# A change to a kernel

A Trainium2 kernel in raw Bass. Each change is traced through the code before it is run; then its result is given, and at the end why.

## The inputs

From the reference program:

~~~python
D_MODEL = 1024
BATCH = 1
SEQ = 512
DEPTH = 1
N_META = 16
BLOCK = 128
N_PAD = BLOCK - N_META
HG_HEADS = 4
HG_DK = 128
HG_DV = 128
HG_WIDTH = HG_HEADS * HG_DK
AT_QHEADS = 8
AT_KVHEADS = 2
AT_GROUP = AT_QHEADS // AT_KVHEADS
AT_HDIM = 64
AT_WIDTH = AT_QHEADS * AT_HDIM
AT_KV_WIDTH = AT_KVHEADS * AT_HDIM
WINDOW = 128
IN_COLS = 4 * HG_WIDTH + AT_WIDTH + 2 * AT_KV_WIDTH + 2 * D_MODEL
PK_HEADS = 8
N_KEYS = 128
N_EXPERTS = N_KEYS * N_KEYS
D_QUERY = 256
D_HALF = D_QUERY // 2
TOPK = 16
TOK_BLOCK = 256
EPS = 1e-6
kernel_name = "hybrid_hgrn2_swa_sink_peer_block"
_drawn_inputs = setup_inputs
def setup_inputs(seed: int = 0) -> dict:
    key = jax.random.key(seed)
    ks = jax.random.split(key, 17)
    f32 = jnp.float32
    nrm = lambda k, shape, s: jax.random.normal(k, shape, f32) * s
    return {
        "x": nrm(ks[0], (BATCH, SEQ, D_MODEL), 1.0),
        "meta_tokens": nrm(ks[1], (N_META, D_MODEL), 1.0),
        "mix_norm_g": 1.0 + nrm(ks[2], (DEPTH, D_MODEL), 0.02),
        "w_in": nrm(ks[3], (DEPTH, D_MODEL, IN_COLS), D_MODEL ** -0.5),
        "b_gate": nrm(ks[4], (DEPTH, 2 * D_MODEL), 0.02),
        "hg_lb_logits": nrm(ks[5], (DEPTH + 1, HG_WIDTH), 0.1),
        "hg_norm_g": 1.0 + nrm(ks[6], (DEPTH, HG_HEADS * HG_DV), 0.02),
        "attn_sinks": nrm(ks[7], (DEPTH, AT_QHEADS), 0.5),
        "w_branch_hg": nrm(ks[8], (DEPTH, HG_HEADS * HG_DV, D_MODEL), (HG_HEADS * HG_DV) ** -0.5),
        "w_branch_attn": nrm(ks[9], (DEPTH, AT_WIDTH, D_MODEL), AT_WIDTH ** -0.5),
        "w_out": nrm(ks[10], (DEPTH, D_MODEL, D_MODEL), D_MODEL ** -0.5),
        "ffn_norm_g": 1.0 + nrm(ks[11], (DEPTH, D_MODEL), 0.02),
        "peer_w_q": nrm(ks[12], (DEPTH, D_MODEL, PK_HEADS * D_QUERY), D_MODEL ** -0.5),
        "peer_subkeys": nrm(ks[13], (DEPTH, PK_HEADS, 2, N_KEYS, D_HALF), D_HALF ** -0.5),
        "peer_u": nrm(ks[14], (DEPTH, N_EXPERTS, D_MODEL), D_MODEL ** -0.5),
        "peer_v": nrm(ks[15], (DEPTH, N_EXPERTS, D_MODEL), 0.5),
        "final_norm_g": 1.0 + nrm(ks[16], (D_MODEL,), 0.02),
    }
def setup_inputs(seed=0):
    import zlib
    import numpy as np
    out = dict(_drawn_inputs(seed))
    spreads = {}
    factors = {'b_gate': 4.14, 'hg_norm_g': 2.715, 'attn_sinks': 61.629, 'final_norm_g': 8.19}
    for name, (base, spread) in spreads.items():
        noise = np.random.default_rng([zlib.crc32(name.encode()), seed]).standard_normal(out[name].shape)
        drawn = base * np.exp(spread * noise) if base else spread * noise
        out[name] = __import__('jax').numpy.asarray(drawn.astype(out[name].dtype))
    for name, factor in factors.items():
        out[name] = (out[name] * factor).astype(out[name].dtype)
    return out
~~~

## The kernel

This version passes the check below. Parts that the changes do not touch are left out, as marked.

~~~python
from contextlib import ExitStack
import concourse.bass as bass
from concourse import mybir
F32 = mybir.dt.float32
F32R = mybir.dt.float32r
U32 = mybir.dt.uint32
BF16 = mybir.dt.bfloat16
ALU = mybir.AluOpType
ACT = mybir.ActivationFunctionType
AX_X = mybir.AxisListType.X
P = 128
D = 1024
DC = D // P
TOK = 512
TT = TOK // P
# ... lines 16 to 31 left out
RH = 8
RS = 2 * RH
NK = 128
TOP = 16
PAIRS = [TOP // (a + 1) for a in range(TOP)]
STARTS = [sum(PAIRS[:a]) for a in range(TOP)]
CAND = sum(PAIRS)
LOWEST = -3.0e38
# ... lines 40 to 50 left out
DENSE = TOK - P
DTILES = TT - 1
GRP = 4
NGRP = NK // GRP
GT = 32
NPIECE = DENSE // GT
BATCH = 8
PB = GT // BATCH
EXTRA = 2 * GT
XP = EXTRA // GT
UCOLS = DENSE - EXTRA
UP = UCOLS // GT
QUAD = P // GT
PIECES = [*range(XP, NPIECE), *range(XP)]
NBATCH = DENSE // BATCH
# ... lines 66 to 78 stand in the diff
SLOTS = 4
ITEMS_FIRST = SLOTS
DOTS = 32
FIN_LOAD = NK - 13
FIN_AT = NK - 6
GATES_TURN = 24
GATES_HG = 24
GATES_MID = 8
GATES_AHEAD = 3
# ... lines 88 to 109 left out
SPLIT = (("hi", "hi"), ("hi", "lo"), ("lo", "hi"))
def need(eng, semaphore, value):
    if not (isinstance(value, int) and value <= 0):
        eng.wait_ge(semaphore, value)
def pair_done(p):
    return p + 1 + p // 4
def meta_done(tt):
    return 5 * tt + 5
def gates_before(n):
    return GATES_TURN + TT * GATES_HG + GATES_MID + min(GATES_AT, GATES_AT * n // (HEADS + 1))
# ... lines 120 to 128 stand in the diff
def blocks_filled(batches):
    return U_TOP + filled(batches) // PRODUCTS
def batches_ahead(n):
    return next(b for b in range(NBATCH + 1) if filled(b) >= PRODUCTS * (n - U_TOP))
def batch_tokens(batch):
    return (EXTRA + batch * BATCH) % DENSE
class Chain:
    def __init__(self, eng, sem):
        self.eng, self.sem, self.count = eng, sem, 0
    def mark(self, ins):
        ins.then_inc(self.sem, 1)
        self.count += 1
        return self.count
    def done(self, ins):
        self.eng.wait_ge(self.sem, self.mark(ins))
    def until(self, count):
        self.eng.wait_ge(self.sem, count)
def build(nc, xT, x, params, sinks, ffn_g, final_g, wstream, uT, u, v, gates_dram, acc_dram, out):
    ctx = ExitStack()
    with ctx:
        BASE = 16512
        def at(name, shape, dt, offset):
            return nc.alloc_sbuf_tensor_at(name, shape, dt, offset=BASE + offset)
        def sem(name):
            return ctx.enter_context(nc.semaphore(name))
        LOW, C, A, B, Z, G0, RING, E, X = -8192, 0, 8192, 41984, 58880, 104960, 137728, 163328, 180224
# ... lines 155 to 227 left out
        q2 = {k: at("q2" + k, [P, 2, TOK], F32R, A + i * 4096) for i, k in enumerate(("hi", "lo"))}
        score = at("score", [P, 2, TT, NK], F32, A + 8192)
        scut = at("scut", [P, 2, TT, NK], F32, A + 12288)
        top_v = at("top_v", [P, TT, RS, TOP], F32, A + 16384)
        top_i = at("top_i", [P, TT, RS, TOP], U32, A + 20480)
        top_f = at("top_f", [P, TT, RS, TOP], F32, A + 24576)
        step_f = at("step_f", [P, TT, RS, TOP], F32, A + 28672)
        cand = at("cand", [P, TT * RH, CAND], F32, A + 32768)
        ccut = at("ccut", [P, TT * RH, CAND], F32, A + 39168)
        best = at("best", [P, TT, RH, TOP], F32, E + 4096)
# ... lines 238 to 247 stand in the diff
        tot = at("tot", [P, 2, TT * RH], F32, E + 49152)
        gidx = at("gidx", [P, P], U32, C + 3456)
        dots = at("dots", [P, P], F32, C + 3968)
        pick_w = at("pick_w", [P, P], F32, C + 4480)
        col_g = at("col_g", [P, DENSE], F32, C + 4992)
        hot_w = at("hot_w", [P, 2, 2, BATCH // 2, NK, 2], BF16, 52224)
        hot_l = at("hot_l", [P, 2, 2, BATCH // 2, NK, 2], BF16, E + 4096)
        lanes = at("lanes", [P, NK, 2], BF16, C + 1536)
        ident_w = at("ident_w", [P, P], BF16, C + 2560)
        tab_ji = at("tab_ji", [P, 2, TT - 1, P], BF16, E + 10240)
        tab_g = at("tab_g", [P, 3, TT - 1, P], BF16, E + 4096)
# ... lines 259 to 269 left out
        dots_x = at("dots_x", [P, EXTRA], F32, 60416 + 15 * UCOLS * 4 + XP * D * 4)
        pick_x = at("pick_x", [P, P], F32, E + 13696)
        ynat_x = at("ynat_x", [P, XP, D], F32, 60416 + 15 * UCOLS * 4)
# ... lines 273 to 277 left out
        rows = [at(f"rows{s}", [P, D], F32, E + o) for s, o in enumerate((32768, 45056, 36864, 40960))]
# ... lines 279 to 315 left out
        ps = ctx.enter_context(nc.psum_tensor("ps", [P, 8, 512], F32))
# ... lines 317 to 325 left out
        S = {n: sem(n) for n in names.split()}
        w_in, g_store, u_in, v_in, gm_in = ([sem(f"{n}{k}") for k in range(2)] for n in ("w_in", "g_store", "u_in", "v_in", "gm_in"))
        row_in = [sem(f"row_in{s}") for s in range(SLOTS)]
        xt_in = [sem(f"xt_in{c}") for c in range(DC)]
        block = ctx.enter_context(nc.Block())
        def head_rows(s):
            return slice(s * HD, (s + 1) * HD)
        words = [ps[:, bank, :].bitcast(BF16) for bank in (2, 3)]
        ji_words, hm_words = (words[k][:, 0:2 * DENSE].rearrange("p (a t) -> p a t", a=2) for k in range(2))
# ... lines 335 to 347 stand in the diff
                sp.dma_start(xt[:, c, :], xT[:, c, :]).then_inc(xt_in[c], 16)
            def load_piece(k, own, landed):
                sp.dma_start(raw[:, k, own], wstream[k, :, own]).then_inc(landed, 16)
            load_x(0)
            load_piece(1, FIRST, S["early_in1"])
# ... lines 353 to 361 left out
            sp.dma_start(sink[:], sinks.to_broadcast([P, AQ])).then_inc(S["sink_in"], 16)
# ... lines 363 to 382 left out
            def next_gates(g, half):
                need(sp, S["prod_ok"], (g - 1) * GRP)
                own = slice(half * NPIECE // 2, (half + 1) * NPIECE // 2)
                sp.dma_start(gmat[:, g % 2, own].rearrange("p c i t -> p (c i t)"),
                             gates_dram[g, :, own.start * GRP * GT:own.stop * GRP * GT]).then_inc(gm_in[g % 2], 16)
# ... lines 388 to 409 left out
            for m in range(NK):
# ... lines 411 to 423 left out
                if m == FIN_LOAD:
                    sp.wait_ge(S["u_mm"], NK)
                    sp.wait_ge(S["prod_ok"], LAG + HOLE_STORES[-1] + 1)
                    sp.dma_start(fin_g[:], final_g.to_broadcast([P, D])).then_inc(S["fin_in"], 16)
# ... lines 428 to 434 left out
        def _(pool):
# ... lines 436 to 454 left out
            def split_lo(n, k, dst):
                pool.wait_ge(S["w_hi"], n + 1)
                pool.tensor_tensor(dst["lo"], raw[:, k, :], dst["hi"].bitcast(F32), ALU.subtract).then_inc(S["w_lo"], 1)
            def spread_lo(n, k):
                pool.wait_ge(S["w_hi"], n + 1)
                pool.tensor_tensor(spaced(k, "lo"), loaded(k), spaced(k, "hi").bitcast(F32), ALU.subtract).then_inc(S["w_lo"], 1)
# ... lines 461 to 476 left out
            for k in range(4):
# ... lines 478 to 481 left out
                pool.tensor_tensor(own, own, rstd[:].unsqueeze(1), ALU.mult).then_inc(S["z_out"], 1)
# ... lines 483 to 503 left out
            def score_sum(r):
# ... lines 505 to 507 left out
                pool.tensor_tensor(score[:, r % 2], own[:, :, 0, :], own[:, :, 1, :], ALU.add).then_inc(S["s_out"], 1)
# ... lines 509 to 513 left out
            def u_split(n, rows_done=0):
                pool.wait_ge(S["u_hi"], n + 1)
                need(pool, S["item_ok"], rows_done)
                pool.tensor_tensor(u_weights("lo", n, False), uraw[:, n % 2, :], u_weights("hi", n, False).bitcast(F32),
                                   ALU.subtract).then_inc(S["u_lo"], 1)
            def gather_x(q):
                need(pool, S["item_ok"], q - SLOTS + 1)
                pool.indirect_dma_start(out=rows[q % SLOTS][:], out_offset=None, in_=u,
                                        in_offset=bass.IndirectOffsetOnAxis(ap=gidx_x[:, q:q + 1], axis=0)
                                        ).then_inc(row_in[q % SLOTS], 16)
            u_split(0)
# ... lines 525 to 538 stand in the diff
                if n == 5:
                    pool.wait_ge(S["topf_ok"], 1)
                    pool.tensor_copy(step_f[:, :, :, 0:1], top_f[:, :, :, 0:1]).then_inc(S["step_ok"], 1)
                if n in (6, 7):
                    own = slice((n - 6) * TT // 2, (n - 5) * TT // 2)
                    pool.tensor_tensor(step_f[:, own, :, 1:TOP], top_f[:, own, :, 1:TOP], top_f[:, own, :, 0:TOP - 1],
                                       ALU.subtract).then_inc(S["step_ok"], 1)
                u_split(n)
            def gather(q):
                n = EXTRA + q
                need(pool, S["item_ok"], n - SLOTS + 1)
# ... lines 550 to 556 stand in the diff
                    if ahead < EXTRA:
                        gather_x(ahead)
                    else:
                        need(pool, S["gidx_ok"], EXTRA + 1 - ahead)
                        gather(ahead - EXTRA)
                    ahead += 1
                if n == U_TOP + U_FILL:
                    pool.wait_ge(S["wx_ok"], 1)
                u_split(n, extra_before(beside))
            assert ahead == EXTRA + SLOTS
# ... lines 567 to 572 left out
        def _(act):
            def split_hi(n, k, dst=None):
# ... lines 575 to 579 left out
                if isinstance(n, int) and n >= T_BRANCH:
                    act.activation(w["hi"][:, k, 0:D] if dst is None else dst, raw[:, k, :], ACT.Copy).then_inc(S["w_hi"], 1)
                else:
                    act.activation(spaced(k, "hi"), loaded(k), ACT.Copy).then_inc(S["w_hi"], 1)
# ... lines 584 to 589 left out
            def piece_hi(k, own, landed, ready):
                act.wait_ge(landed, 16)
                act.activation(w["hi"][:, k, own], raw[:, k, own], ACT.Copy).then_inc(S[ready], 1)
            act.wait_ge(S["par_in"], 16)
            for c in range(DC):
                act.wait_ge(xt_in[c], 16)
                act.activation(y["hi"][:, SLOT[c], 0:LEN], xt[:, c, :], ACT.Copy, scale=mix_g[:, c:c + 1]).then_inc(S["yhi_ok"], 1)
# ... lines 597 to 606 left out
            for c in range(DC):
                if c == SQUARES_FIRST:
                    act.wait_ge(S["w_used"], 1)
                    split_hi(2, 0)
                    act.activation(spans(zm[:, 0]), ps[:, 0:2, 0:SPAN], ACT.Copy).then_inc(S["z_copied"], 1)
                act.activation(xsq[:, c, :], xt[:, c, :], ACT.Square).then_inc(S["xsq_ok"], 1)
            act.wait_ge(S["w_used"], 2)
            act.activation(spans(zm[:, 1]), ps[:, 4:6, 0:SPAN], ACT.Copy).then_inc(S["z_copied"], 1)
# ... lines 615 to 618 left out
            act.activation(lbw[:, 3:5], lbw[:, 1:3], ACT.Exp).then_inc(S["lb_exp"], 1)
            def z_pair(it, dst, shift, meta, slots=range(2)):
                for k in slots:
# ... lines 622 to 626 left out
                    else:
                        act.activation(dst[:, own, :], ps[:, 4 * k:4 * k + 1, :], ACT.Copy).then_inc(S["z_copied"], 1)
# ... lines 629 to 632 left out
            def gate_out(t):
                act.wait_ge(S["w_used"], T_GATE + t + 1)
                act.activation(gates[:, t, :], ps[:, 2 + t % 2, :], ACT.Copy).then_inc(S["gate_copied"], 1)
# ... lines 636 to 643 left out
            def keys_hi(s):
# ... lines 645 to 648 left out
                for half in range(2):
                    dst = key_raw[head_rows(half), s].rearrange("p (i x) -> p i x", x=CUR)
                    act.activation(dst[:, :, META:CUR], own, ACT.Copy)
                    act.activation(dst[:, :, 0:META], first, ACT.Copy).then_inc(S["key_split"], 1)
                act.wait_ge(S["key_split"], 3 * s + 2)
                act.activation(key_hi[:, s], key_raw[:, s], ACT.Copy).then_inc(S["key_split"], 1)
# ... lines 655 to 659 left out
            def queries_hi(tt):
                need(act, S["asc_mm"], 4 * (tt - 1))
                for s in range(2):
                    kv = head_rows(s)
                    act.activation(query[kv, tt % 2, s], aq_z[kv, :, tt * P:(tt + 1) * P], ACT.Copy).then_inc(S["query_hi"], 1)
# ... lines 665 to 669 left out
            for tt in range(TT):
# ... lines 671 to 674 left out
                for r in range(PER):
                    c = tt * PER + r
                    act.activation(o_sq[:, r, :], ps[:, tt % 2, r * P:(r + 1) * P], ACT.Square,
                                   accum_out=o_stat[:, 0, c:c + 1]).then_inc(S["o_sum"], 1)
# ... lines 679 to 689 left out
            def exponentials(p):
# ... lines 691 to 693 left out
                for s in range(2):
                    act.activation(atp[:, p % 2, s, lo:KEYS + 1], atsc[:, p % 4, s, lo:KEYS + 1], ACT.Exp, bias=atstat[:, 0, s:s + 1],
                                   accum_out=atstat[:, 1, s:s + 1]).then_inc(S["aexp"], 1)
# ... lines 697 to 742 left out
            act.dma_start(ffn_row[:], ffn_g.to_broadcast([P, D])).then_inc(S["ffn_in"], 16)
            for c in range(DC):
# ... lines 745 to 750 left out
                act.activation(m["hi"][:, c, :], mtmp[:, c % 2, 0, :], ACT.Copy).then_inc(S["m_hi"], 1)
            def split_keys(k):
                split_hi(T_KEYS + k, k, keys["hi"][:, k * RH:(k + 1) * RH, :].rearrange("p r n -> p (r n)"))
            def mean_square(tt):
                act.wait_ge(S["acc_ok"], 2 * tt + 2)
                act.activation(ysq[:, tt % 2, :], acc[:, tt, :], ACT.Square,
                               accum_out=rowstat[:, 0, tt:tt + 1]).then_inc(S["ss_ok"], 1)
# ... lines 758 to 779 left out
            for x_ in range(XP):
                for g in range(QUAD):
                    act.dma_start(ynat_x[g * GT:(g + 1) * GT, x_, :], ynat[x_ * GT:(x_ + 1) * GT, 1, :]).then_inc(S["ynx_in"], 16)
# ... lines 783 to 789 left out
            def u_split(n, k):
# ... lines 791 to 795 left out
                act.activation(u_weights("hi", n, n >= LAG), u_raw(n, k), ACT.Copy).then_inc(S["u_hi"], 1)
            for n in range(RS + 1):
# ... lines 798 to 800 left out
                if n < RS:
                    act.wait_ge(S["w_used"], T_KEYS + n + 1)
                    need(act, S["s_mm"], n - 1)
                    act.activation(q2["hi"][:, n % 2, :], ps[:, n % 2, :], ACT.Copy).then_inc(S["q_hi"], 1)
                    if T_WQ + n + 2 < N_TILES:
                        split_hi(T_WQ + n + 2, n % 2)
                if n >= 1:
                    act.wait_ge(S["s_mm"], n)
                    need(act, S["s_out"], n - 2)
                    bank = 2 + (n - 1) % 2 * 2
                    act.activation(halfscore[:, (n - 1) % 2].rearrange("p (b t) a n -> p b (t a n)", b=2), ps[:, bank:bank + 2, :],
                                   ACT.Copy).then_inc(S["s_half"], 1)
# ... lines 813 to 825 left out
            def squares(tt):
                rows_ = ps[:, 2 * tt:2 * tt + 2, :].rearrange("p b d -> p (b d)") if tt else acc[:, 0, :]
                act.activation(fin_sq[:], rows_, ACT.Square, accum_out=rowstat[:, 0, tt:tt + 1]).then_inc(S["fss_ok"], 1)
# ... lines 829 to 832 left out
            def v_split(m):
                act.wait_ge(v_in[m % 2], m // 2 * 16 + 16)
                need(act, S["v_mm"], m - 1)
                act.activation(vw["hi"][:, m % 2, :], vraw[:, m % 2, :], ACT.Copy).then_inc(S["v_hi"], 1)
            def weight_hi(m):
                act.wait_ge(S["prod_ok"], m + 1)
                need(act, S["v_mm"], m - 1)
                act.activation(act_w["hi"][:, m % 2, :], prod[:, m % 2, :], ACT.Copy).then_inc(S["aw_hi"], 1)
            for n in range(U_TOP):
# ... lines 842 to 860 stand in the diff
            def gates_out(batch):
                o, s = batch // PB, batch % PB
                c = PIECES[o]
                for q in range(2):
                    act.wait_ge(S["g_mm"], 2 * batch + q + 1)
                    if s == q == 0:
                        need(act, g_store[o % 2], o // 2 * 16)
                    t = s * BATCH + q * 4
                    act.activation(piece[o % 2][:, :, t:t + 4].rearrange("p i t -> p t i"),
                                   ps[:, 4 + batch % 2 * 2 + q, :].rearrange("p (t i) -> p t i", t=4), ACT.Copy
# ... lines 871 to 884 left out
            for batch in range(NBATCH):
                for n in range(blocks_filled(max(batch - 1, 0)), blocks_filled(batch)):
                    block_done(n)
                if batch == NMAIN - 4:
                    act.wait_ge(S["item_ok"], EXTRA)
# ... lines 890 to 905 left out
            for vb in range(NK):
# ... lines 907 to 914 left out
                if vb - 1 in summed:
                    c = summed.index(vb - 1)
                    act.wait_ge(S["item_ok"], EXTRA + DOTS * (c + 1))
                    act.activation(dots[:, c * DOTS:(c + 1) * DOTS], dots[:, c * DOTS:(c + 1) * DOTS], ACT.Gelu
                                     ).then_inc(S["dots_gelu"], 1)
                if vb == FIN_AT:
                    act.wait_ge(S["item_ok"], EXTRA + ITEMS)
# ... lines 922 to 942 left out
        def _(dve):
# ... lines 944 to 1134 left out
            def attention_lo(tt):
                own = slice(tt * P, (tt + 1) * P)
                dve.wait_ge(S["oat_hi"], tt + 1)
                dve.tensor_tensor(oat["lo"][:, :, own], ps[:, tt % 2, :].rearrange("p (c t) -> p c t", c=4),
                                  oat["hi"][:, :, own].bitcast(F32), ALU.subtract).then_inc(S["oat_ok"], 1)
            dve.wait_ge(S["consts"], 1)
            for i in range(HEADS):
# ... lines 1142 to 1153 left out
                if i in HG_LO:
                    h = HG_LO.index(i)
                    dve.wait_ge(S["ohg_hi"], h + 1)
                    dve.tensor_tensor(ohg["lo"][:, h, :], o_hg[:, h, :], ohg["hi"][:, h, :].bitcast(F32),
                                      ALU.subtract).then_inc(S["ohg_ok"], 1)
# ... lines 1159 to 1161 left out
            for c in range(DC):
# ... lines 1163 to 1168 left out
                dve.tensor_tensor(mtmp[:, s, 0, :], mtmp[:, s, 0, :], mtmp[:, s, 1, :], ALU.add).then_inc(S["br_f"], 1)
                dve.wait_ge(S["m_hi"], c + 1)
                dve.tensor_tensor(m["lo"][:, c, :], mtmp[:, s, 0, :], m["hi"][:, c, :].bitcast(F32),
                                  ALU.subtract).then_inc(S["m_ok"], 1)
            dve.wait_ge(S["w_lo"], T_OUT + HELD[0] - 1)
            for c in range(HELD[0] - 1, DC):
                hi, lo = (held[c][p][:] for p in ("hi", "lo")) if c in HELD else (w[p][:, c % 2, 0:D] for p in ("hi", "lo"))
                dve.wait_ge(S["w_hi"], T_OUT + c + 1)
                dve.tensor_tensor(lo, raw[:, c % 2, :], hi.bitcast(F32), ALU.subtract).then_inc(S["w_lo"], 1)
            dve.wait_ge(S["acc_in"], 16 * TT)
            dve.wait_ge(S["ffn_in"], 16)
            def turned_lo(tt):
                for n in (2 * tt, 2 * tt + 1):
                    dve.wait_ge(S["ht_hi"], n + 1)
                    dve.tensor_tensor(turned_hT("lo", n), ps[:, n, :].rearrange("p (c t) -> p c t", c=4),
                                      turned_hT("hi", n).bitcast(F32), ALU.subtract).then_inc(S["ht_ok"], 1)
            for tt in range(TT):
                for n in (2 * tt, 2 * tt + 1):
# ... lines 1187 to 1191 left out
                    dve.tensor_tensor(own, own, ps[:, n, :], ALU.add).then_inc(S["acc_ok"], 1)
# ... lines 1193 to 1217 left out
            for n in range(RS + 1):
                if n < RS:
                    dve.wait_ge(S["q_hi"], n + 1)
                    dve.tensor_tensor(q2["lo"][:, n % 2, :], ps[:, n % 2, :], q2["hi"][:, n % 2, :].bitcast(F32),
                                      ALU.subtract).then_inc(S["q_ok"], 1)
# ... lines 1223 to 1226 left out
            while a < TOP:
                same = PAIRS.count(PAIRS[a])
                wide = PAIRS[a]
                dst = cand[:, :, STARTS[a]:STARTS[a] + same * wide].rearrange("p n (a b) -> p n a b", b=wide)
                ins = dve.tensor_tensor(dst, tv[:, :, 0, a:a + same].unsqueeze(3).to_broadcast([P, TT * RH, same, wide]),
                                        tv[:, :, 1, 0:wide].unsqueeze(2).to_broadcast([P, TT * RH, same, wide]), ALU.add)
                a += same
# ... lines 1234 to 1290 stand in the diff
            for x_ in range(XP):
                for g in range(QUAD):
                    ins = dve.scalar_tensor_tensor(out=gidx_x[g * GT:(g + 1) * GT, x_ * GT:(x_ + 1) * GT], in0=tile1(ei, x_, g),
                                                   scalar=float(NK), in1=tile1(ej, x_, g), op0=ALU.mult, op1=ALU.add)
# ... lines 1295 to 1300 stand in the diff
                                  ALU.subtract).then_inc(S["u_lo"], 1)
            def v_split(m):
                dve.wait_ge(S["v_hi"], m + 1)
                dve.tensor_tensor(vw["lo"][:, m % 2, :], vraw[:, m % 2, :], vw["hi"][:, m % 2, :].bitcast(F32),
                                  ALU.subtract).then_inc(S["v_lo"], 1)
            def weigh(m):
# ... lines 1307 to 1312 left out
                need(dve, S["aw_ok"], m - 1)
                own = tokens_in_pieces(prod[:, m % 2, :])
                dve.tensor_copy(own[:, 0:XP], gmat[:, g % 2, 0:XP, m % GRP, :])
                stored_ = stored_act(m)
                dve.tensor_tensor(split_as(own[:, XP:NPIECE], stored_), in_pieces(stored_),
                                  split_as(gmat[:, g % 2, XP:NPIECE, m % GRP, :], stored_), ALU.mult).then_inc(S["prod_ok"], 1)
            def weight_lo(m):
# ... lines 1320 to 1330 stand in the diff
                dve.wait_ge(row_in[n % SLOTS], n // SLOTS * 16 + 16)
                if q < P:
                    dve.scalar_tensor_tensor(out=row[:], in0=row[:], scalar=1.0, in1=ynat[:, 0, :], op0=ALU.mult,
                                             op1=ALU.mult, accum_out=dots[:, k:k + 1]).then_inc(S["item_ok"], 1)
                else:
                    if k % DOTS == 0:
                        dve.wait_ge(S["dots_ok"], k // DOTS + 1)
                    if k:
                        dve.wait_ge(S["item_ok"], n)
                    dve.scalar_tensor_tensor(out=acc[:, 0, :], in0=row[:], scalar=pick_w[:, k:k + 1], in1=acc[:, 0, :],
                                             op0=ALU.mult, op1=ALU.add).then_inc(S["item_ok"], 1)
# ... lines 1342 to 1379 left out
            for batch in range(NMAIN):
# ... lines 1381 to 1383 left out
                if batch == NMAIN - 2:
# ... lines 1385 to 1388 left out
                    middle_and_low(own, tab_x, own).then_inc(S["wx_ok"], 1)
# ... lines 1390 to 1445 left out
        def _(pe):
# ... lines 1447 to 1544 left out
            def rows(c):
# ... lines 1546 to 1586 left out
            for tt in range(TT):
                gates_at = GATES_TURN + tt * GATES_HG
                ahead = 0 if tt else GATES_AHEAD
# ... lines 1590 to 1743 left out
            U_ORDER = [(a, b, c) for c in range(DC) for a, b in SPLIT[:2]] + [(*SPLIT[2], c) for c in range(DC)]
# ... lines 1745 to 1759 left out
            for n in range(RS + 1):
# ... lines 1761 to 1773 left out
                if n >= 1:
                    r = n - 1
                    pe.wait_ge(S["q_ok"], n)
                    need(pe, S["s_half"], r - 1)
                    for tt in range(TT):
                        bank, first, own = 2 + r % 2 * 2 + tt // 2, tt % 2 * 2 * NK, parts(q2, r % 2, slice(tt * P, (tt + 1) * P))
                        pe.matmul(ps[:, bank, first:first + 2 * NK].rearrange("p (a n) -> p a n", a=2), own["hi"],
# ... lines 1781 to 1812 stand in the diff
                        for tt in range(TT - 1):
                            ins = pe.transpose(lo_words(tt * P, (tt + 1) * P), tab_g[:, 2, tt, :], ident_w[:])
                        ins.then_inc(S["gate_mm"], 1)
                    u_product(n, n % 2, i)
            def gate_batch(batch, own):
                pe.wait_ge(S["hot_ok"], batch + 1)
                for q in range(2):
                    bank = 4 + own % 2 * 2 + q
                    need(pe, S["g_out"], 2 * batch + (q - 3))
# ... lines 1822 to 1828 left out
            for batch in range(NBATCH):
                if batch == NMAIN - 1:
                    pe.wait_ge(S["wx_ok"], 1)
                    pe.wait_ge(S["hot_ok"], NMAIN)
# ... lines 1833 to 1854 left out
            def v_block_for_sum(m, k):
# ... lines 1856 to 1858 left out
                rest = [j for j in range(2 * DTILES) if j not in (t - 1, t)] + [t - 1] * (t > 0)
# ... lines 1860 to 1961 left out
    ins = [nc.dram_tensor(k, t.shape, F32, kind="ExternalInput").ap() for k, t in arrays.items()]
# ... lines 1963 to 1968 left out
~~~

## The check

Each version is built for the chip and then run in the instruction-level simulator with its race detector on. The run must end, and the outputs must be finite and agree with the reference within bounds. A version can fail by a data race, a semaphore race, a deadlock, NaN or inf, wrong values, a read of memory that it has not written, or a refusal by the build. The simulator fills memory that was never written with NaN and refuses most reads of bytes that still belong to an earlier tile. The race detector takes semaphore waits and drains, with what follows from them, as order. Queue order serves between TensorE's matmuls and transposes, except in the row-tile case below; on another engine it does not order a compute instruction's write after an earlier compute instruction's read, whatever the distance. It also counts as data races, when nothing orders them, two engines on one PSUM bank and 32-partition quadrant, reads included; two matmuls from different row tiles of one tiling mode into one bank and quadrant; and two Pool instructions in which different Q7 cores both read or both write the same 16 partitions, the cores being counted from each operand's start partition. A wait on an engine's compute instruction covers its earlier compute instructions. Most reads of SBUF or PSUM bytes last written under another tensor's name are refused, padding included.

## Change 1, to the kernel above

~~~diff
--- before.py
+++ after.py
@@ -66,13 +66,19 @@
 NMAIN = UCOLS // BATCH
 XBATCH = NBATCH - NMAIN
 PRODUCTS = 3 * DC
-U_TOP = 22
+U_TOP = 24
 LAG = 70
-U_FILL = 38
+U_FILL = 36
 X_FILL = 4
 NPAIR = NK - LAG
 assert U_TOP % 2 == 0 and LAG % 2 == 0 and U_TOP + U_FILL + X_FILL < LAG - 2
-SUMS_POS, SUMS_I, SUMS_J = U_TOP - 6, U_TOP - 5, U_TOP - 3
+SUMS_POS, SUMS_I, SUMS_J = (8, 16), (9, 18), (13, 21)
+TURN_J, TURN_G = (SUMS_J[1], PRODUCTS // 2), (SUMS_J[1] + 2, 0)
+EXPONENTS = (7, 16)
+HT = TT // 2
+HTOK = HT * P
+EARLY_X = {16: 2, 17: 4, 19: 6, 20: 8, 22: 10, 23: 12, 24: 14}
+ITEMS_X = (4, 8, 12)
 U_BY_POOL = LAG - 4
 G_FIRST = 12
 ITEMS = 2 * P
@@ -120,9 +126,9 @@
 def gate_blocks_done(first, last):
     return range(first // (3 * DC), last // (3 * DC))
 def items_before(m):
-    return min(ITEMS, ITEMS_FIRST + (46 * min(m, NPAIR) + 22 * max(m - NPAIR, 0) + 15) // 16)
+    return min(ITEMS, ITEMS_FIRST + (47 * min(m, NPAIR) + 21 * max(m - NPAIR, 0) + 15) // 16)
 def extra_before(batch):
-    return min(EXTRA, EXTRA * batch // (NMAIN - 4))
+    return min(EXTRA, ITEMS_X[-1] + (EXTRA - ITEMS_X[-1]) * batch // (NMAIN - 4))
 def filled(batches):
     main, last = min(batches, NMAIN), max(batches - NMAIN, 0)
     return 3 * (PRODUCTS * U_FILL * main // (3 * NMAIN)) + 3 * (PRODUCTS * X_FILL * last // (3 * XBATCH))
@@ -238,10 +244,9 @@
         pos_u = at("pos_u", [P, TT * RH, TOP], U32, E + 6144)
         ei = at("ei", [P, TT, RH, TOP], F32, E + 8192)
         picks = TT * RH * TOP
-        steps = [at("steps0", [P, 14, picks], F32R, A), at("steps1", [P, 8, picks], F32R, A + 32768),
-                 at("steps2", [P, 8, picks], F32R, E + 16384)]
-        below = at("below", [P, 8, picks], F32R, E + 32768)
-        clip = at("clip", [P, picks], F32R, A + 49152)
+        steps = [at(f"steps{c}", [P, TOP, picks // 2], F32R, o) for c, o in enumerate((A, E + 16384))]
+        below = at("below", [P, RH, picks // 2], F32R, A + 16384)
+        clip = at("clip", [P, picks // 2], F32R, A + 49152)
         identr = at("identr", [P, P], F32R, C + 4480)
         ej = at("ej", [P, TT, RH, TOP], F32, E + 12288)
         gate = at("gate", [P, TT, RH, TOP], F32, E + 14336)
@@ -335,13 +340,13 @@
         def lo_words(first, last):
             return words[0][:, 2 * DENSE + first:2 * DENSE + last] if last <= 2 * P else \
                 words[1][:, 2 * DENSE + first - 2 * P:2 * DENSE + last - 2 * P]
-        def step_of(c, a):
-            n = (c * TOP + a) % (2 * TOP - 2)
-            return steps[0][:, n] if n < 14 else steps[1][:, n - 14] if n < 22 else steps[2][:, n - 22]
+        def of_half(h):
+            return slice(h * HTOK, (h + 1) * HTOK)
         def grid(t):
-            return t.rearrange("p (t h k) -> p t h k", t=TT, h=RH)
-        def key_step(c, a):
-            return step_f[:].rearrange("p t (h c) a -> p t h c a", c=2)[:, :, :, c, a:a + 1].to_broadcast([P, TT, RH, TOP])
+            return t.rearrange("p (t h k) -> p t h k", t=HT, h=RH)
+        def key_step(c, a, h):
+            own = step_f[:, h * HT:(h + 1) * HT].rearrange("p t (h c) a -> p t h c a", c=2)
+            return own[:, :, :, c, a:a + 1].to_broadcast([P, HT, RH, TOP])
         @block.sync
         def _(sp):
             def load_x(c):
@@ -525,14 +530,14 @@
             score_sum(RS - 2)
             u_split(1)
             score_sum(RS - 1)
+            ahead = 0
             for n in range(2, U_TOP + 1):
-                if n == U_TOP - 1:
-                    pool.wait_ge(S["gx_ok"], 1)
-                    gather_x(0)
-                    gather_x(1)
-                if n == U_TOP:
-                    gather_x(2)
-                    gather_x(3)
+                if n in EARLY_X:
+                    if ahead == 0:
+                        pool.wait_ge(S["gx_ok"], 1)
+                    while ahead < EARLY_X[n]:
+                        gather_x(ahead)
+                        ahead += 1
                 if n == 10:
                     pool.tensor_copy(lanes[:], iota[:].unsqueeze(2).to_broadcast([P, NK, 2]))
                     pool.tensor_copy(ident_w[:], ident[:]).then_inc(S["lanes_ok"], 1)
@@ -550,7 +555,6 @@
                 pool.indirect_dma_start(out=rows[n % SLOTS][:], out_offset=None, in_=u if q < P else v,
                                         in_offset=bass.IndirectOffsetOnAxis(ap=gidx[:, q % P:q % P + 1], axis=0)
                                         ).then_inc(row_in[n % SLOTS], 16)
-            ahead = SLOTS
             for n in range(U_TOP + 1, U_BY_POOL):
                 beside = batches_ahead(n) if n < U_TOP + U_FILL else NMAIN
                 while ahead < EXTRA + SLOTS and ahead - SLOTS < extra_before(min(NMAIN, beside - 1)):
@@ -842,19 +846,25 @@
                 if n == 2:
                     act.wait_ge(S["tops_ok"], RS)
                     act.activation(top_f[:], top_i[:], ACT.Copy).then_inc(S["topf_ok"], 1)
-                if n == 13:
-                    act.wait_ge(S["soft"], 1)
-                    act.activation(gate[:], gate[:], ACT.Exp).then_inc(S["soft_exp"], 1)
-                if n == SUMS_I:
-                    act.wait_ge(S["isum_mm"], 1)
-                    act.activation(ei[:], grid(ps[:, 6, :]), ACT.Copy).then_inc(S["ei_ok"], 1)
-                    act.activation(tab_ji[:, 1], ps[:, 6, P:TOK].rearrange("p (t k) -> p t k", k=P), ACT.Copy).then_inc(S["ti_ok"], 1)
-                    act.wait_ge(S["gate_ok"], 1)
-                    act.activation(tab_g[:, 0], gate[:, 1:TT].rearrange("p t h k -> p t (h k)"), ACT.Copy).then_inc(S["tg_ok"], 1)
-                if n == SUMS_J:
-                    act.wait_ge(S["jsum_mm"], 1)
-                    act.activation(ej[:], grid(ps[:, 7, :]), ACT.Copy).then_inc(S["ej_ok"], 1)
-                    act.activation(tab_ji[:, 0], ps[:, 7, P:TOK].rearrange("p (t k) -> p t k", k=P), ACT.Copy).then_inc(S["tj_ok"], 1)
+                if n in EXPONENTS:
+                    h = EXPONENTS.index(n)
+                    own = gate[:, h * HT:(h + 1) * HT]
+                    act.wait_ge(S["soft"], h + 1)
+                    act.activation(own, own, ACT.Exp).then_inc(S["soft_exp"], 1)
+                if n in SUMS_I:
+                    h = SUMS_I.index(n)
+                    act.wait_ge(S["isum_mm"], h + 1)
+                    act.activation(ei[:, h * HT:(h + 1) * HT], grid(ps[:, 6, of_half(h)]), ACT.Copy).then_inc(S["ei_ok"], 1)
+                    if h == 1:
+                        act.activation(tab_ji[:, 1], ps[:, 6, P:TOK].rearrange("p (t k) -> p t k", k=P), ACT.Copy).then_inc(S["ti_ok"], 1)
+                if n in SUMS_J:
+                    h = SUMS_J.index(n)
+                    act.wait_ge(S["jsum_mm"], h + 1)
+                    act.activation(ej[:, h * HT:(h + 1) * HT], grid(ps[:, 7, of_half(h)]), ACT.Copy).then_inc(S["ej_ok"], 1)
+                    if h == 1:
+                        act.activation(tab_ji[:, 0], ps[:, 7, P:TOK].rearrange("p (t k) -> p t k", k=P), ACT.Copy).then_inc(S["tj_ok"], 1)
+                        act.wait_ge(S["gate_ok"], 2)
+                        act.activation(tab_g[:, 0], gate[:, 1:TT].rearrange("p t h k -> p t (h k)"), ACT.Copy).then_inc(S["tg_ok"], 1)
                 if n < U_TOP - 1:
                     u_split(n + 2, n % 2)
                     gelu(n)
@@ -1234,57 +1244,76 @@
             chain.done(ins)
             dve.wait_ge(S["ynx_in"], 16 * QUAD * XP)
             bests = best[:].rearrange("p t h k -> p (t h) k")
-            for n in range(TT * RH):
-                ins = dve.max(bests[:, n, 0:8], cand[:, n, :])
-            chain.done(ins)
-            for n in range(TT * RH):
-                dve.max_index(pos_u[:, n, 0:8], bests[:, n, 0:8], cand[:, n, :])
-            for n in range(TT * RH):
-                ins = dve.match_replace(ccut[:, n, :], bests[:, n, 0:8], cand[:, n, :], LOWEST)
-            chain.done(ins)
-            for n in range(TT * RH):
-                ins = dve.max(bests[:, n, 8:16], ccut[:, n, :])
-            chain.done(ins)
-            for n in range(TT * RH):
-                ins = dve.max_index(pos_u[:, n, 8:16], bests[:, n, 8:16], ccut[:, n, :])
-            ins.then_inc(S["cand_ok"], 1)
             gs = gate[:].rearrange("p t h k -> p (t h) k")
-            dve.wait_ge(S["cand_ok"], 1)
-            dve.tensor_tensor(gs, bests, bests[:, :, 0:1].to_broadcast([P, TT * RH, TOP]), ALU.subtract).then_inc(S["soft"], 1)
-            pos, posb = grid(ps[:, 4, :]), grid(ps[:, 5, :])
             flat_tile = lambda t: t[:, 0].rearrange("p h k -> p (h k)")
             flat_pos = pos_u[:].rearrange("p n k -> p (n k)")
+            def own_lists(h):
+                return range(h * HT * RH, (h + 1) * HT * RH)
+            def first_bests(h):
+                for n in own_lists(h):
+                    ins = dve.max(bests[:, n, 0:8], cand[:, n, :])
+                chain.done(ins)
+                for n in own_lists(h):
+                    dve.max_index(pos_u[:, n, 0:8], bests[:, n, 0:8], cand[:, n, :])
+                for n in own_lists(h):
+                    ins = dve.match_replace(ccut[:, n, :], bests[:, n, 0:8], cand[:, n, :], LOWEST)
+                return chain.mark(ins)
+            def last_bests(h, replaced):
+                chain.until(replaced)
+                for n in own_lists(h):
+                    ins = dve.max(bests[:, n, 8:16], ccut[:, n, :])
+                chain.done(ins)
+                for n in own_lists(h):
+                    ins = dve.max_index(pos_u[:, n, 8:16], bests[:, n, 8:16], ccut[:, n, :])
+                ins.then_inc(S["cand_ok"], 1)
+                dve.wait_ge(S["cand_ok"], h + 1)
+                own = slice(own_lists(h)[0], own_lists(h)[-1] + 1)
+                dve.tensor_tensor(gs[:, own], bests[:, own], bests[:, own, 0:1].to_broadcast([P, HT * RH, TOP]), ALU.subtract
+                                  ).then_inc(S["soft"], 1)
+            def positions(h):
+                need(dve, S["posb_mm"], h)
+                own = ps[:, 4, of_half(h)]
+                chain.done(dve.tensor_copy(own, flat_pos[:, of_half(h)]))
+                dve.tensor_scalar(clip[:], own, float(STARTS[RH]), None, ALU.min)
+                for a in range(1, RH + 1):
+                    ins = dve.tensor_scalar(below[:, a - 1, :], own, float(STARTS[a]), -float(PAIRS[a - 1]),
+                                            ALU.is_ge, ALU.mult)
+                ins.then_inc(S["pos_ok"], 1)
+            def row_steps(h):
+                dve.wait_ge(S["step_ok"], 3)
+                need(dve, S["isum_mm"], h)
+                for a in range(TOP):
+                    ins = dve.scalar_tensor_tensor(out=grid(steps[0][:, a]), in0=grid(ps[:, 4, of_half(h)]), scalar=float(STARTS[a]),
+                                                   in1=key_step(0, a, h), op0=ALU.is_ge, op1=ALU.mult)
+                ins.then_inc(S["isteps_ok"], 1)
+            def column_steps(h):
+                dve.wait_ge(S["posb_mm"], h + 1)
+                need(dve, S["jsum_mm"], h)
+                for b in range(TOP):
+                    ins = dve.scalar_tensor_tensor(out=grid(steps[1][:, b]), in0=grid(ps[:, 5, of_half(h)]), scalar=float(b),
+                                                   in1=key_step(1, b, h), op0=ALU.is_ge, op1=ALU.mult)
+                ins.then_inc(S["jsteps_ok"], 1)
+            def normalised(h):
+                own = slice(own_lists(h)[0], own_lists(h)[-1] + 1)
+                dve.wait_ge(S["soft_exp"], h + 1)
+                chain.done(dve.tensor_reduce(tot[:, 0, own], gs[:, own], AX_X, ALU.add))
+                chain.done(dve.reciprocal(tot[:, 1, own], tot[:, 0, own]))
+                dve.tensor_tensor(gs[:, own], gs[:, own], tot[:, 1, own].unsqueeze(2).to_broadcast([P, HT * RH, TOP]),
+                                  ALU.mult).then_inc(S["gate_ok"], 1)
+            def item_x(q):
+                row = rows[q % SLOTS]
+                dve.wait_ge(row_in[q % SLOTS], q // SLOTS * 16 + 16)
+                dve.scalar_tensor_tensor(out=row[:], in0=row[:], scalar=1.0, in1=ynat_x[:, q // GT, :], op0=ALU.mult,
+                                         op1=ALU.mult, accum_out=dots_x[:, q:q + 1]).then_inc(S["item_ok"], 1)
             dve.tensor_copy(identr[:], ident[:])
-            chain.done(dve.tensor_copy(ps[:, 4, :], flat_pos))
-            dve.tensor_scalar(clip[:], ps[:, 4, :], float(STARTS[RH]), None, ALU.min)
-            for a in range(1, RH + 1):
-                ins = dve.tensor_scalar(below[:, a - 1, :], ps[:, 4, :], float(STARTS[a]), -float(PAIRS[a - 1]),
-                                        ALU.is_ge, ALU.mult)
-            ins.then_inc(S["pos_ok"], 1)
-            dve.wait_ge(S["step_ok"], 3)
-            for a in range(TOP):
-                ins = dve.scalar_tensor_tensor(out=grid(step_of(0, a)), in0=pos, scalar=float(STARTS[a]),
-                                               in1=key_step(0, a), op0=ALU.is_ge, op1=ALU.mult)
-            ins.then_inc(S["isteps_ok"], 1)
-            dve.wait_ge(S["soft_exp"], 1)
-            chain.done(dve.tensor_reduce(tot[:, 0, :], gs, AX_X, ALU.add))
-            chain.done(dve.reciprocal(tot[:, 1, :], tot[:, 0, :]))
-            dve.tensor_tensor(gs, gs, tot[:, 1, :].unsqueeze(2).to_broadcast([P, TT * RH, TOP]),
-                              ALU.mult).then_inc(S["gate_ok"], 1)
-            dve.wait_ge(S["posb_mm"], 1)
-            for b in range(TOP):
-                if b == TOP - 2:
-                    dve.wait_ge(S["isum_mm"], 1)
-                ins = dve.scalar_tensor_tensor(out=grid(step_of(1, b)), in0=posb, scalar=float(b), in1=key_step(1, b),
-                                               op0=ALU.is_ge, op1=ALU.mult)
-            ins.then_inc(S["jsteps_ok"], 1)
-            def middle_and_low(rest, tab, source):
-                chain.done(dve.tensor_tensor(rest, source, tab[:, 0], ALU.subtract))
-                chain.done(dve.tensor_copy(tab[:, 1], rest))
-                return dve.tensor_tensor(tab[:, 2], rest, tab[:, 1], ALU.subtract)
-            dve.wait_ge(S["tg_ok"], 1)
-            middle_and_low(col_g[:].rearrange("p (t k) -> p t k", k=P), tab_g, gate[:, 1:TT].rearrange("p t h k -> p t (h k)")
-                           ).then_inc(S["tg_ok"], 1)
+            replaced = first_bests(0)
+            last_bests(0, replaced)
+            positions(0)
+            row_steps(0)
+            replaced = first_bests(1)
+            column_steps(0)
+            normalised(0)
+            last_bests(1, replaced)
             dve.wait_ge(S["ei_ok"], 1)
             dve.wait_ge(S["ej_ok"], 1)
             tile1 = lambda t, x_, g: t[x_ * GT:(x_ + 1) * GT, 1].rearrange("p h k -> p (h k)")[:, g * GT:(g + 1) * GT]
@@ -1295,6 +1324,23 @@
             ins.then_inc(S["gx_ok"], 1)
             dve.scalar_tensor_tensor(out=gidx[:], in0=flat_tile(ei), scalar=float(NK), in1=flat_tile(ej),
                                      op0=ALU.mult, op1=ALU.add).then_inc(S["gidx_ok"], 1)
+            positions(1)
+            row_steps(1)
+            for q in range(0, ITEMS_X[0]):
+                item_x(q)
+            column_steps(1)
+            normalised(1)
+            for q in range(ITEMS_X[0], ITEMS_X[1]):
+                item_x(q)
+            def middle_and_low(rest, tab, source):
+                chain.done(dve.tensor_tensor(rest, source, tab[:, 0], ALU.subtract))
+                chain.done(dve.tensor_copy(tab[:, 1], rest))
+                return dve.tensor_tensor(tab[:, 2], rest, tab[:, 1], ALU.subtract)
+            dve.wait_ge(S["tg_ok"], 1)
+            middle_and_low(col_g[:].rearrange("p (t k) -> p t k", k=P), tab_g, gate[:, 1:TT].rearrange("p t h k -> p t (h k)")
+                           ).then_inc(S["tg_ok"], 1)
+            for q in range(ITEMS_X[1], ITEMS_X[2]):
+                item_x(q)
             def u_split(n):
                 dve.wait_ge(S["u_hi"], n + 1)
                 dve.tensor_tensor(u_weights("lo", n, n >= LAG), u_raw(n, n % 2), u_weights("hi", n, n >= LAG).bitcast(F32),
@@ -1320,11 +1366,6 @@
                 dve.wait_ge(S["aw_hi"], m + 1)
                 dve.tensor_tensor(act_w["lo"][:, m % 2, :], prod[:, m % 2, :], act_w["hi"][:, m % 2, :].bitcast(F32),
                                   ALU.subtract).then_inc(S["aw_ok"], 1)
-            def item_x(q):
-                row = rows[q % SLOTS]
-                dve.wait_ge(row_in[q % SLOTS], q // SLOTS * 16 + 16)
-                dve.scalar_tensor_tensor(out=row[:], in0=row[:], scalar=1.0, in1=ynat_x[:, q // GT, :], op0=ALU.mult,
-                                         op1=ALU.mult, accum_out=dots_x[:, q:q + 1]).then_inc(S["item_ok"], 1)
             def item(q):
                 n, k = EXTRA + q, q % P
                 row = rows[n % SLOTS]
@@ -1781,32 +1822,34 @@
                                   keyparts[:, :, r, :], start=True, stop=False)
                         ins = pe.matmul(ps[:, bank, first:first + NK], own["lo"], keys["hi"][:, r], start=False, stop=True)
                     ins.then_inc(S["s_mm"], 1)
-            def added(bank, tiles):
+            def added(bank, h, tiles):
                 for i, t in enumerate(tiles):
-                    ins = pe.matmul(ps[:, bank, :], identr[:], t, start=i == 0, stop=i == len(tiles) - 1)
+                    ins = pe.matmul(ps[:, bank, of_half(h)], identr[:], t, start=i == 0, stop=i == len(tiles) - 1)
                 return ins
             def turned_picks(dst, tab):
                 for tt in range(TT - 1):
                     ins = pe.transpose(dst[:, tt * P:(tt + 1) * P], tab[:, tt, :], ident_w[:])
                 return ins
             for n in range(1, U_TOP):
-                if n == SUMS_POS:
-                    pe.wait_ge(S["pos_ok"], 1)
-                    added(5, [clip[:]] + [below[:, a - 1, :] for a in range(1, RH + 1)]).then_inc(S["posb_mm"], 1)
-                if n == SUMS_I:
-                    pe.wait_ge(S["isteps_ok"], 1)
-                    added(6, [step_of(0, a) for a in range(TOP)]).then_inc(S["isum_mm"], 1)
-                if n == SUMS_J:
-                    pe.wait_ge(S["jsteps_ok"], 1)
-                    added(7, [step_of(1, b) for b in range(TOP)]).then_inc(S["jsum_mm"], 1)
+                for h in range(2):
+                    if n == SUMS_POS[h]:
+                        pe.wait_ge(S["pos_ok"], h + 1)
+                        added(5, h, [clip[:]] + [below[:, a - 1, :] for a in range(1, RH + 1)]).then_inc(S["posb_mm"], 1)
+                    if n == SUMS_I[h]:
+                        pe.wait_ge(S["isteps_ok"], h + 1)
+                        added(6, h, [steps[0][:, a] for a in range(TOP)]).then_inc(S["isum_mm"], 1)
+                    if n == SUMS_J[h]:
+                        pe.wait_ge(S["jsteps_ok"], h + 1)
+                        added(7, h, [steps[1][:, b] for b in range(TOP)]).then_inc(S["jsum_mm"], 1)
+                if n == SUMS_J[1]:
                     pe.wait_ge(S["ti_ok"], 1)
                     pe.wait_ge(S["lanes_ok"], 1)
                     turned_picks(ji_words[:, 1], tab_ji[:, 1]).then_inc(S["ei_mm"], 1)
                 for i in range(len(U_ORDER)):
-                    if n == SUMS_J and i == len(U_ORDER) // 2:
+                    if (n, i) == TURN_J:
                         pe.wait_ge(S["tj_ok"], 1)
                         turned_picks(ji_words[:, 0], tab_ji[:, 0]).then_inc(S["ej_mm"], 1)
-                    if n == SUMS_J + 1 and i == 0:
+                    if (n, i) == TURN_G:
                         pe.wait_ge(S["tg_ok"], 2)
                         for part in range(2):
                             turned_picks(hm_words[:, part], tab_g[:, part])
~~~

### Trace

1. The diff, in order.
 - Constants: U_TOP 24, U_FILL 36; the SUMS_*, TURN_*, EXPONENTS, EARLY_X and ITEMS_X schedules; `items_before` and `extra_before`.
 - Tensors: `steps` becomes two [P,16,256] F32R at A and E+16384; `below` [P,8,256] moves to A+16384; `clip` becomes [P,256] at A+49152.
 - Helpers: `of_half`, `grid`, `key_step` work on half the token tiles.
 - Pool: gathers of the extra rows start at n=16, following EARLY_X; `ahead = SLOTS` goes.
 - ACT: exponentials at n=7 and 16; ei at 9 and 18; ej at 13 and 21; `tg_ok` moves to 21.
 - DVE: candidate search, positions (banks 4, 5), steps, normalisation in two halves; gidx_x and gidx between them; 12 early items.
 - PE: sums in halves of banks 5, 6, 7; turned picks at (21,12) and (23,0).

2. Constants. U_TOP+U_FILL+X_FILL = 24+36+4 = 64 < 68, so the assert holds, and U_TOP is even. The total is 64 in the old code too (22+38+4). `extra_before(0)` is 12, and the Pool loop starts with ahead = EARLY_X[23] = 14. U_TOP+1 = 25 runs the while loop when ahead-4 = 10 < 12, with beside-1 passed as possibly -1 or 0. NMAIN = 320/8 = 40, so `extra_before(-1)` is 12 + (52*-1)//36 = 10, and 10 < 10 is false; no gather then. Either way there is no over-run.

3. Bytes of the moved tensors. picks = 4*8*16 = 512, half 256, 1024 bytes a row. steps0: A..A+16384. steps1: E+16384..E+32768. below: 8 rows, A+16384..A+24576. Tenants of A: q2 to A+8192, score to A+12288, scut to A+16384, top_v A+16384..20480, top_i A+20480..24576, top_f to A+28672, step_f to A+32768, cand to A+39168, ccut to A+45568. So below[0..3] lies on top_v and below[4..7] exactly on top_i. Old `below` was at E+32768 and touched neither.

4. Does anything still read top_v when below is written? Its last printed reads are the cand additions on DVE, followed by `chain.done(ins)`, which waits for the last of them and so covers the earlier ones. This closes for top_v.

5. Does anything still read top_i? ACT at block n=2: `act.wait_ge(S["tops_ok"], RS)` then `act.activation(top_f[:], top_i[:], ACT.Copy).then_inc(S["topf_ok"], 1)`. DVE writes below in `positions(0)`: `dve.tensor_scalar(below[:, a - 1, :], own, ...)` for a = 1..8; a = 5..8 land on top_i. An order needs DVE to wait on something after that ACT copy. DVE waits between the cand additions and this write: chain (own), `ynx_in`, chain in `first_bests(0)`, chain and `cand_ok` in `last_bests(0)` (own), `need(dve, S["posb_mm"], 0)` which emits nothing, and the chain wait on the bank 4 copy.

6. Does `ynx_in` carry the order? Its DMAs are issued by `act.dma_start(ynat_x...)`, printed in the ACT stream before `for n in range(U_TOP)`, so before the n=2 copy. Their completion says nothing of that later copy. The first DVE wait that follows from topf_ok is `dve.wait_ge(S["step_ok"], 3)`: Pool waits topf_ok and then increments. It stands in `row_steps(0)`, after `positions(0)`. Of the moved tensors only steps0, written after that same wait, covered top_i in the old code.

7. Could the left-out DVE lines 1223 to 1226 hold the wait? They stand before the cand additions. The printed lines show none on topf_ok, and the first printed wait that follows from it is the later step_ok one. From the end of line 1226 on, everything to `positions(0)` is printed. The ACT read and the DVE write therefore have no printed order in this direction. tops_ok orders only DVE's earlier top_i writes before the ACT read. The time of about a hundred DVE instructions between is not an order.

8. PSUM banks of the second half. Bank 5: `added(5, 1, ...)` waits pos_ok 2, incremented by positions(1), which DVE issues after column_steps(0) read bank 5; the wait covers it. Bank 6: ACT reads half 0 for ei_ok; PE's half 1 waits isteps_ok 2, and DVE waited `ei_ok` 1 before. Bank 7: the same through `ej_ok` 1 and jsteps_ok 2. DVE's reads of bank 4 meet no PE write. A start=True on half 1 clears written bits, not data, as the Trainium skill's PSUM page says, and half 0's group was closed.

9. Buffer reuse in halves. steps0: row_steps(1) waits isum_mm 1. steps1: column_steps(1) waits jsum_mm 1. below and clip: positions(1) waits posb_mm 1. All close. The gate half 0 is normalised after soft_exp 1, and ACT's whole-gate copy waits gate_ok 2.

10. Deadlock. gx_ok needs ei_ok 1 and ej_ok 1, from PE 9 and 13; Pool waits for it at n=16, after u_split(15). posb_mm 2 comes at PE block 16 and needs pos_ok 2, which needs isum/jsum progress of half 0, and also step_ok 3, posb_mm 1 and soft_exp 1. u_lo of 16 follows Pool's gathers of rows 0 and 1, with no item needed. At n=19 row 5 needs item_ok 2; items 0..3 follow row_steps(1), and gathers 2 and 3 were issued at n=17. At n=22 row 9 needs item_ok 6, after column_steps(1) and soft_exp 2 (ACT n=16). At n=24 row 13 needs item_ok 10; items 8..11 follow tg_ok 1 at ACT n=21, and PE 21 needs isum half 1 (18) and jsteps 2. No cycle shows.

11. Rows. DVE's items read rows after row_in; the gather q waits item_ok q-3, which covers item q-4. Rows at E+32768..49152 no longer share bytes with below. This closes.

12. Weighing. The one fault found is DVE's write of below[4..7] over top_i with no wait on the ACT copy out of top_i. The missing order is in the program text, so a detector going by waits reports it on every schedule. It comes before any value error. The forecast is a data race in SBUF; the doubt left is an unseen wait in the four omitted lines.

Verdict before the run: it fails with a data race (chance of passing: 10 in 100).

### Result

The version failed with a data race.

~~~text
RaceCondition: Single-core race (core 0)
WRITE(below_141) without proper synchronization with prior op READ(top_i_131) which is Activation instruction #333, but this WRITE is only synchronized with Activation instructions through #328.
Prior Instruction I-3434 : ACT Activation wait:S[tops_ok]>=16 out=[dt.float32@top_f_132_set:[[1024, 128], [1, 1024]]] in=[dt.uint32@top_i_131_set:[[1024, 128], [1, 1024]], 0, 1, 0] func=ActivationFunctionType.Copy  update:S[topf_ok]++1
Current Instruction I-6382 : DVE TensorScalarPtr out=[dt.float32r@below_141_set+1024:[[2048, 128], [1, 256]]] in=[dt.float32@ps_set+2048:[[4096, 128], [1, 256]], 36, -3] op0=AluOpType.is_ge reverse0=False op1=AluOpType.mult reverse1=False apply_transpose=False is_tensor_scalar_addr=False is_scalar_tensor_tensor=False is_tensor_tensor_scan=False negate_second_output=False 
~~~

## Trying a fix

Steps 5 to 7 found this: the message's WRITE(below_141) at element 1024, scalars 36 and -3, is `a` = 5, unordered after Activation #333 reading `top_i`. A `topf_ok` wait in `positions` supplies the missing order and keeps the new layout and schedule.

~~~diff
--- before.py
+++ after.py
@@ -1273,4 +1273,5 @@
             def positions(h):
                 need(dve, S["posb_mm"], h)
+                dve.wait_ge(S["topf_ok"], 1)
                 own = ps[:, 4, of_half(h)]
                 chain.done(dve.tensor_copy(own, flat_pos[:, of_half(h)]))
~~~

`topf_ok` rises when the copy out of `top_i` ends, so every write of `below` now follows it. That copy needs `tops_ok`, whose increments precede the candidate search, and nothing from `positions`, so no cycle arises. The count is one, with no later increment. What remains is a second fault behind the first: `dots_x`, `rows` and `steps1` are written earlier than before, and some former tenants of their bytes stand in left-out lines. Chance of passing: 77 in 100.

The patched version passed the check.

The run confirms the cause, and no second fault showed; the patched version was not run on a chip. The wait on `topf_ok` cures the fault: it holds the writes of `below` until the ACT copy has ended. It gives up only the freedom of the bank 4 copy, `clip` and the first four rows of `below`, which lie on `top_v`, to precede that copy; they stand behind the wait too. For the second half it is already met. No other printed place needs mending.

## Why change 1 failed

A write over bytes that another engine may still read needs a wait that follows from that read. The rule comes from the check's terms and the message. Before the change the wait on `step_ok` stood ahead of the writes of `steps0`, which then lay over `top_i`.

The Trainium skill's architecture page calls unsynchronised concurrent access to the same memory a real hazard, so on a chip with ACT late enough `top_f` could take wrong indices; the frequency is not run.

The trace in hindsight. Steps 3, 5 and 6 decided it: the byte overlap, the missing wait, and `step_ok` coming too late.

Step 2 is false twice. "ahead = EARLY_X[23] = 14": `EARLY_X[23]` is 12, and 14 is `EARLY_X[24]`. "beside-1 passed as possibly -1 or 0 ... no gather then": `filled(1)` is 21 and `filled(2)` is 42, so `batches_ahead(25)` is 2, the argument is 1, `extra_before(1)` is 13, and gathers 14, 15 and 16 are issued.

Step 9 calls ACT's copy out of `gate` a whole-gate copy; it reads `gate[:, 1:TT]`, tiles 1 to 3, so both halves, and the wait for `gate_ok` 2 is still the one it needs.

Step 7 left a doubt over lines 1223 to 1226; the result settles it.

To carry over. When a scratch tensor is moved onto bytes of an earlier one, list every engine that still reads or writes the old tensor. For each, find a wait on the engine that writes the new tensor, before its first write to the shared bytes, that follows from that access; a wait that guarded another tensor over the same bytes may come too late.
